# A change to a kernel

A Trainium2 kernel in raw Bass. Each change is traced through the code before it is run; then its result is given, and at the end why.

## The inputs

From the reference program:

~~~python
D_MODEL = 1024
BATCH = 1
SEQ = 256
DEPTH = 1
CHUNK = 64
EPS = 1e-6
GLA_HEADS = 4
GLA_DK = 128
GLA_DV = 128
GLA_LOWRANK = 16
GLA_TAU = 16.0
GLA_QK = GLA_HEADS * GLA_DK
GLA_V = GLA_HEADS * GLA_DV
SGU_GROUPS = 4
SGU_GROUP_DIM = 128
SGU_BLOCK = 128
SGU_W = SGU_GROUPS * SGU_GROUP_DIM
PEER_HEADS = 8
PEER_DKEY = 256
PEER_NKEYS = 128
PEER_TOPK = 16
PEER_EXPERTS = PEER_NKEYS * PEER_NKEYS
PEER_TOKEN_BLOCK = 128
IN_COLS = (GLA_QK, GLA_QK, GLA_V, GLA_V, GLA_LOWRANK, SGU_W, SGU_W, D_MODEL, D_MODEL)
IN_WIDTH = sum(IN_COLS)
ATTN_HEADS = 8
ATTN_QK_DIM = 32
ATTN_V_DIM = 2 * ATTN_QK_DIM
ATTN_WIDTH = ATTN_HEADS * ATTN_V_DIM
Q_BLOCK = 128
SSM_HEADS = 16
SSM_HEAD_DIM = 64
SSM_WIDTH = SSM_HEADS * SSM_HEAD_DIM
SSM_GROUPS = 2
SSM_HEADS_PER_GROUP = SSM_HEADS // SSM_GROUPS
SSM_STATE = 128
CONV_WIDTH = 4
CHUNK_2 = 128
MIX_WIDTH = ATTN_WIDTH + SSM_WIDTH
D_FF = 2816
Q_COLS = ATTN_HEADS * 2 * ATTN_QK_DIM
K_COLS = ATTN_HEADS * 2 * ATTN_QK_DIM
def setup_inputs(seed=0):
    out = dict(first_inputs(seed))
    for name, value in second_inputs(seed + 1).items():
        if name != "x":
            out[name + "_2"] = value
    return out
def setup_inputs(seed=0):
    import zlib
    import numpy as np
    out = dict(_drawn_inputs(seed))
    spreads = {}
    factors = {'gla_norm_g': 7.925,
     'sgu_ln_g': 11.824,
     'sgu_ln_b': 11.82,
     'sgu_b': 8.311,
     'lambda_q1_2': 8.0,
     'lambda_k1_2': 6.248,
     'lambda_k2_2': 45.925,
     'attn_subln_g_2': 3.068,
     'conv_b_2': 3.429,
     'ffn2_post_g_2': 3.571,
     'norm2_g': 2.829}
    for name, (base, spread) in spreads.items():
        noise = np.random.default_rng([zlib.crc32(name.encode()), seed]).standard_normal(out[name].shape)
        drawn = base * np.exp(spread * noise) if base else spread * noise
        out[name] = __import__('jax').numpy.asarray(drawn.astype(out[name].dtype))
    for name, factor in factors.items():
        out[name] = (out[name] * factor).astype(out[name].dtype)
    return out
~~~

## The kernel

This version passes the check below. Parts that the changes do not touch are left out, as marked.

~~~python
import math
from contextlib import ExitStack
import concourse.bass as bass
from concourse import mybir
P = 128
T, D = 256, 1024
NT, NK = T // P, D // P
RING = 3
PART = 1024
ITEM = 2 * PART
NBUF = 3
EPS = 1e-6
GLA_H, GLA_TAU, CH = 4, 16.0, 64
LOWR = 16
PEER_H, TOPK, NKEYS = 8, 16, 128
ONES = 8
# ... lines 17 to 21 left out
AT_H, AT_D, AT_V = 8, 32, 64
LAMBDA_INIT = 0.8 - 0.6 * math.exp(0.0)
SSM_H, SSM_G, SSM_P = 16, 2, 64
XC = 12
CONVW = 4
NORM_PARTS = [2, 2, 2, 2, 4, 2, 4, 2, 4]
# ... lines 28 to 38 left out
S_WA, S_WB, S_WO, S_WQ, S_EXP = (4 * n for n in (10, 11, 12, 14, 18))
# ... lines 40 to 46 left out
S_FFA = S_EXP + 2 * P
S_MIX = S_FFA + 3 * NF
S_XB, S_AQ, S_AK, S_AV, S_ZZ = (S_MIX + 4 * n for n in (0, 3, 4, 5, 6))
S_WM = S_MIX + 32
S_FFB = S_WM + 12
S_END = S_FFB + 3 * NF
COLS = {}
_at = 0
for _name, _n in (("norm1", 8), ("norm2", 8), ("gla", 4), ("ffa", 8), ("mix", 8), ("ffb", 8), ("subln", 1),
                  ("ssm", 8), ("sgub", 4)):
# ... lines 57 to 60 left out
MAIN, USE_PART = [], {}
# ... lines 62 to 72 left out
        USE_PART[name] = _parts - 1
        MAIN.append((name, who))
def _by_feature(a, b, wa, wb):
    _part(), _part(main=a), _use((a, wa)), _part(), _part(main=b), _use((b, wb))
# ... lines 77 to 122 left out
def _feed_forward(base, last):
    _part(), _part(other=("gu_done", base + 1))
    for f in range(NF - 1):
        _part(), _part(other=("gu_done", base + f + 2)), _part(other=("fa_used", (NF - 1) * (base > 0) + f + 1))
    _part(main=last + "3")
    _use(*[(f"{last}{i}", "dve") for i in range(4)])
assert _parts == S_FFA
FFA_COUNT = _counted
# ... lines 131 to 137 stand in the diff
_use(*[(f"ss{i}", "act") for i in range(4, 8)])
for _r in range(4):
# ... lines 140 to 155 left out
for _name, _ in MAIN:
# ... lines 157 to 168 left out
def before_in(ring, n):
    return next((m for m in range(n - 1, -1, -1) if ring[m] == ring[n]), None)
T_PART = {"n1": -3, "ya": S_WA - 9, "yb": S_WA, "mg": S_WO - 1, "n2": S_WQ - 1, "idx": S_G - 2,
          "ffa": S_FFA - 1, "mix": S_MIX - 1, "dtt": S_MIX + 1, "xs": S_AK - 1, "bm": S_AK - 1, "pt": S_WM - 1, "att": S_WM - 1,
          "ssm": S_WM + 2, "ffb": S_FFB - 1}
TSTAGES = [("n1", 4), ("ya", 2), ("yb", 2), ("mg", 4), ("n2", 4), ("idx", 2), ("ffa", 4), ("mix", 4),
           ("dtt", 1), ("xs", 4), ("bm", 1), ("pt", 6), ("att", 2), ("ssm", 4), ("ffb", 4)]
T_AT, _n = {}, 0
# ... lines 177 to 182 stand in the diff
for _name, _k in TSTAGES:
    if _name in STREAMS:
        STREAM_AT[_name] = _n
        _n += _k
def reads_upto(i, who):
    return sum(1 for _, e in MAIN[:i + 1] if e == who)
def program(nc, x, panels1, experts, ffa, panels2, ffb, cols, conv_cols, w_low, w_gate_up, w_sgu, k12, w_dt,
# ... lines 190 to 194 left out
    AX = mybir.AxisListType.X
# ... lines 196 to 198 left out
    with ctx:
        def sb(name, shape, dt=f32):
            return ctx.enter_context(nc.sbuf_tensor(name, shape, dt))
        def sem(name):
            return ctx.enter_context(nc.semaphore(name))
# ... lines 204 to 206 left out
        arena = sb("arena", [P, P * T])
        X = sb("X", [P, NT, D])
# ... lines 209 to 215 left out
        C = sb("C", [P, NCOLS + 3])
        small = sb("small", [P, 24])
        nst = small[:, 0:20].rearrange("p (a n) -> p a n", a=2)
        warm = [small[:, 20 + n:21 + n] for n in range(4)] + [C[:, NCOLS:NCOLS + 1]]
        eps, eps4 = C[:, NCOLS + 1:NCOLS + 2], C[:, NCOLS + 2:NCOLS + 3]
        ps = ctx.enter_context(nc.psum_tensor("ps", [P, 8, 512], f32))
# ... lines 222 to 288 left out
        XN2 = cut(NT, D)
        XRAW = cut(XC, T + CONVW - 1)
        XBC = cut(XC, T)
        Z = cut(NT, D)
        AQ, AK = cut(4, T), cut(4, T)
        AV = cut(NT, 512)
        XS, XD = cut(NT, D), cut(NT, D)
        PR = cut(4, 4, 384)
        AOUT = cut(NT, 512)
        YOFF = cut(D)
# ... lines 299 to 302 left out
        WD = cut(NK, SSM_H)
        DT, DU, AD = cut(NT, SSM_H), cut(NT, SSM_H), cut(NT, SSM_H)
        ECUM = cut(3, SSM_H)
        SMALL = cut(3, SSM_H)
        LAM = cut(4, AT_D)
        LS = cut(8)
        AMAX, ASUM = cut(16, 2), cut(16, 2)
        PG = cut(D)
        SSTATE = cut(2, 512)
        TA0 = cut(SSM_H, P)
        CONV = cut(XC, CONVW + 1)
        DTT = cut(T)
        prf = PR.rearrange("p a b c -> p (a b c)")
        AT = Cut(2048)(24, P)
        at_aout = 2048 + XC * (T + CONVW - 1) + XC * T + 2048 + 2048 + 1024 + 4096 + 6144
        TA = [TA0, Cut(at_aout)(SSM_H, P)]
        W = [XN2.rearrange("p a b -> p (a b)").rearrange("p (h s) -> p h s", h=SSM_H), TA0]
        XDS = Cut(2048)(D)
        XSKIP = XBC[:, 0:8, :].rearrange("p c t -> p (c t)").rearrange("p (a d) -> p a d", a=NT)
        ASQ = prf[:, 3072:4096].rearrange("p (t n) -> p t n", t=NT)
        SSQ = Z
        HID, HAf = sel[:, 0:2], sel[:, 2]
        RSB = YOFF[:, 0:T]
        SQUARES = [Z, Cut(at_aout - 13312)(NT, D)]
        FG = XBC.rearrange("p c t -> p (c t)")[:, 0:D]
        ONE1 = [t[:, SPARE_BUF].rearrange("p (j c) -> p j c", j=ONES) for t in (whi, wlo)]
        ONE2 = raw[:, SPARE_SLOT].rearrange("p (b j c) -> p b j c", b=2, j=ONES)
        slot_ready = [sem(f"slot_ready{s}") for s in range(RING)]
        part_hi, part_lo, part_used = sem("part_hi"), sem("part_lo"), sem("part_used")
        xt_hi, xt_lo, xt_b = sem("xt_hi"), sem("xt_lo"), sem("xt_b")
        x_in = [sem(f"x_in{tt}") for tt in range(NT)]
        cols_in, low_in, consts_in, rows_in = sem("cols_in"), sem("low_in"), sem("consts_in"), sem("rows_in")
        final_in, post_in, mix_in, out_done = sem("final_in"), sem("post_in"), sem("mix_in"), sem("out_done")
        pool_const, pool_const2 = sem("pool_const"), sem("pool_const2")
        dve_step, act_step, dve_hidden = sem("dve_step"), sem("act_step"), sem("dve_hidden")
        main_done = sem("main_done")
        main_read = {"act": sem("main_read_act"), "dve": sem("main_read_dve")}
        t_done = sem("t_done")
        t_read = [sem("t_read_0"), sem("t_read_1")]
        norm_sq, norm_ms, norm_sd, norm_out = sem("norm_sq"), sem("norm_ms"), sem("norm_sd"), sem("norm_out")
        x_new, x_half, x_piece = sem("x_new"), sem("x_half"), sem("x_piece")
        yf_ready, rs_ready, rs_spread = sem("yf_ready"), sem("rs_ready"), sem("rs_spread")
# ... lines 345 to 347 left out
        ya_ready, vn_ready, yb_ready, merged, masked = (sem("ya_ready"), sem("vn_ready"), sem("yb_ready"),
                                                        sem("merged"), sem("masked"))
        top_shift, top_exp, sel_ready = sem("top_shift"), sem("top_exp"), sem("sel_ready")
        hot_ready, one_ready, one_scaled = sem("hot_ready"), sem("one_ready"), sem("one_scaled")
        beside_ones, beside_done = sem("beside_ones"), sem("beside_done")
        gate_mm, gate_out, gate_mul = sem("gate_mm"), sem("gate_out"), sem("gate_mul")
        h_sum, gate_sum = sem("h_sum"), sem("gate_sum")
        h_done, gelu_done, a_ready, a_used = sem("h_done"), sem("gelu_done"), sem("a_ready"), sem("a_used")
# ... lines 356 to 362 stand in the diff
        w_ready, ssm_gated, ssm_sq, ssm_y = sem("w_ready"), sem("ssm_gated"), sem("ssm_sq"), sem("ssm_y")
        def bank(name):
            return ps[:, MAIN_BANK[MAIN_AT[name]]]
        def claim(pe, name):
            i = before_in(MAIN_BANK, MAIN_AT[name])
            if i is not None:
                who = MAIN[i][1]
                pe.wait_ge(main_read[who], reads_upto(i, who))
        def read_out(eng, name):
            i = MAIN_AT[name]
            who = MAIN[i][1]
            eng.wait_ge(main_read[who], reads_upto(i, who))
        def arrived(eng, name):
# ... lines 376 to 387 stand in the diff
                j = i - T_AT[stage]
                if 0 <= j < pairs:
# ... lines 390 to 438 left out
        def _(sp):
# ... lines 440 to 470 left out
            with sp.Fori(0, BESIDE // 4 - 1, 1) as i:
                for s in range(2):
                    slot = ITEM_SLOT[I_G + s]
                    sp.wait_ge(part_lo, i * 4 + (S_G + 2 * s + 2))
                    sp.dma_start(raw[:, slot, :], beside[i * 2 + (2 + s)]).then_inc(slot_ready[slot], 16)
            stream(I_PRE, P - EARLY // 2, experts[EARLY // 2:], S_PRE)
            sp.dma_start(FG, row_post[0:1, :].broadcast_to([P, D])).then_inc(final_in, 16)
            stream(FFA0, FFI, ffa, S_FFA)
            for j in range(FFB0 - MIX0):
# ... lines 480 to 486 stand in the diff
        def _(pool):
            pool.iota(IOTA, pattern=[[1, P]], base=0, channel_multiplier=0,
# ... lines 489 to 508 left out
            for g in range(4):
                pool.affine_select(out=WS[:, g, 0:CH], in_=WS[:, g, 0:CH], compare_op=ALU.is_ge, fill=0.0,
                                   base=CH - 1, pattern=[[0, CH]], channel_multiplier=-1).then_inc(masked, 1)
# ... lines 512 to 534 left out
        def _(pe):
            def transposes(stage, srcs, norm=None, waits=None, pieces=None, scales=None):
                for j in range((len(srcs) + 3) // 4):
                    t_claim(pe, stage, j)
                    if waits is not None:
                        pe.wait_ge(*waits(j))
                    four = list(enumerate(srcs[4 * j:4 * j + 4]))
                    for n, (q, s) in enumerate(four[0::2] + four[1::2]):
                        if norm is not None and j == 0 and n in (0, 2):
                            pe.wait_ge(norm_out, 2 * norm + n // 2 + 1)
                        if pieces is not None and j % 2 == 0 and n in (0, 2):
                            pieces(j + n // 2)
                        if scales is None:
                            last = pe.transpose(t_bank(stage, j)[:, P * q:P * q + P], s, ident[:, :])
                        else:
                            last = pe.matmul(t_bank(stage, j)[:, P * q:P * q + P], s, scales[:, q % 2, :], start=True,
                                             stop=True)
                    last.then_inc(t_done, 1)
            def tiles(src, n):
                return [src[:, tt, P * k:P * k + P] for k in range(n) for tt in range(NT)]
# ... lines 555 to 568 left out
            def u_part(out, p):
                wh = whi[:, buf(p)].rearrange("p (k e) -> p k e", k=NK)
                wl, x3 = low_weights(p).rearrange("p (k e) -> p k e", k=NK), third_acts(p)
                for k in range(NK):
                    chunk_in(k)
                    last = products(out, (wh[:, k], wl[:, k]), (XTh[:, k], XTl[:, k], x3[:, k]), False,
                                    k == 0, k == NK - 1)
                return last
            def u_wide(out, p):
                wh = whi[:, buf(p)].rearrange("p (k e) -> p k e", k=NK)
                wl = wlo[:, buf(p)].rearrange("p (k e) -> p k e", k=NK)
                for k in range(NK):
                    chunk_in(k)
                    if k == NK - 1:
                        pe.matmul(out[:, T:], wl[:, k], XTh[:, k], start=False, stop=False)
                    last = pe.matmul(out, wh[:, k], XT[:, k], start=k == 0, stop=k == NK - 1)
                    if k < NK - 1:
                        pe.matmul(out[:, T:], wl[:, k], XTh[:, k], start=False, stop=False)
                return last
            def v_part(outs, p, acts, start, stop, order=range(4), claims=None):
                last = []
                for i in order:
                    tt, hf = i // 2, i % 2
# ... lines 592 to 636 left out
            def by_feature(names, p):
                for c in range(2 * len(names)):
                    if c % 2 == 0:
                        claim(pe, names[c // 2])
                    pe.wait_ge(part_lo, p + c + 1)
                    u_part(bank(names[c // 2])[:, T * (c % 2):T * (c % 2) + T], p + c)\
                        .then_inc(main_done if c % 2 else part_used, 1)
            def new_stream(stage):
                chunks_of[0] = stage
            def spread_scales(i, out):
                for tt in range(NT):
                    last = pe.matmul(out[:, P * tt:P * tt + P], nst[:, i % 2, 8 + tt:9 + tt].broadcast_to([P, P]),
                                     ident[:, :], start=True, stop=True)
                last.then_inc(rs_spread, 1)
            pe.wait_ge(pool_const, 8)
            transposes("n1", tiles(X, NK), pieces=lambda n: pe.wait_ge(x_in[n % 2], 16))
# ... lines 653 to 714 left out
            transposes("ya", tiles(O, 4))
            by_token(["gb00", "gb01"], 32)
            pe.wait_ge(yb_ready, 1)
            transposes("yb", tiles(SU, 4))
# ... lines 719 to 724 left out
            transposes("mg", tiles(XN, NK), waits=lambda j: (merged, 2 + j // 2 * 2))
# ... lines 726 to 728 left out
            transposes("n2", tiles(X, NK), norm=0, scales=DG)
# ... lines 730 to 817 left out
            for b in range(2):
                pe.wait_ge(part_lo, S_LATE + b + 1)
# ... lines 820 to 822 left out
                    expert(i * UN + (EARLY + s), S_LATE + 2 + 2 * s, s % 2)
            output(P - 2, S_EXP + 2 * P - 2, S_EXP + 2 * P - 1, 0)
# ... lines 825 to 840 stand in the diff
                    last = v_part([bank(name) for name in outs], p, hidden_acts(b), start, stop)
                    if stop:
                        for ins in last:
                            ins.then_inc(main_done, 1)
# ... lines 845 to 849 left out
                def chunk(f, s, start=False):
                    gate_up(f + 1, s0 + 2 + 3 * s, f * 3 + (s0 + 3), (s + 1) % 2, wait_bank=not start,
                            spread=start)
# ... lines 853 to 858 left out
                chunk(NF - 2, 0)
                down(NF - 1, s0 + 3 * NF - 1, s0 + 3 * NF, 1, stop=True)
# ... lines 861 to 867 stand in the diff
            for k in range(NK):
                chunk_in(k)
                c = slice(SSM_H * k, SSM_H * k + P)
# ... lines 871 to 877 stand in the diff
                last = pe.transpose(t_bank("dtt", 0)[:, SSM_H * tt:SSM_H * tt + SSM_H],
                                    DTT[0:SSM_H, P * tt:P * tt + P], ident[0:SSM_H, 0:SSM_H])
# ... lines 880 to 950 left out
            for tt in range(NT):
# ... lines 952 to 956 left out
                last.then_inc(main_done, 1)
            within_tokens(1)
            pe.wait_ge(att_y, 1)
            transposes("att", tiles(AOUT, 4))
            names = [f"wm{i}" for i in range(4)]
            new_stream("att")
            wide_panel(names, S_WM, range(4), claims=True, ends=False)
# ... lines 964 to 970 stand in the diff
        def _(act):
            steps = [0]
            parts = [0]
            def split_to(p):
                for q in range(parts[0], p + 1):
                    round_part(act, q)
                parts[0] = max(parts[0], p + 1)
            def limit(p):
                for end in (S_PRE, S_END):
                    if p < end:
                        return min(p + 2, end - 1)
            def take(name):
                split_to(limit(USE_PART[name]))
                act.wait_ge(main_done, MAIN_AT[name] + 1)
                return bank(name)
            def after(name):
                split_to(limit(USE_PART[name]))
                read_out(act, name)
# ... lines 989 to 991 left out
            def link(ins):
                steps[0] += 1
                ins.then_inc(act_step, 1)
                act.wait_ge(act_step, steps[0])
            def read_done(ins):
                ins.then_inc(main_read["act"], 1)
# ... lines 998 to 1022 left out
            def turned(stage, pairs, dst, gain=None):
                for j in t_mine(1, stage, pairs):
                    turned_pair(stage, j)
                    for q in range(2):
                        k = 2 * j + q
                        last = act.activation(dst[:, k, :], t_bank(stage, j)[:, T * q:T * q + T], ACT.Copy,
                                              scale=1.0 if gain is None else gain(k))
                    last.then_inc(t_read[1], 1)
            def stream_hi(stage, pairs=None):
                c0, gain = STREAMS[stage]
                for j in pairs or range(dict(TSTAGES)[stage]):
                    turned_pair(stage, j)
                    for q in range(2):
                        k = 2 * j + q
                        into = HAh[:, k, :] if stage == "ya" and j == 0 else XTh[:, c0 + k, :]
                        last = act.activation(into, t_bank(stage, j)[:, T * q:T * q + T], ACT.Copy,
                                              scale=col(gain, k) if gain else 1.0)
                    last.then_inc(xt_hi, 1)
# ... lines 1041 to 1073 left out
            def gate_halves(name, dst):
                for hf in range(2):
                    for tt in range(NT):
                        b = take(f"{name}{hf}{tt}")
                        read_done(act.activation(dst[:, tt, 512 * hf:512 * hf + 512], b, ACT.Sigmoid,
                                                 scale=rs1[tt]))
# ... lines 1080 to 1086 left out
            tiles = [X[:, tt, :] for tt in range(NT)]
# ... lines 1088 to 1121 left out
            def gate_scale(g, b):
                act.wait_ge(hot_ready, g + 1)
                for j in range(BY_ACT):
                    last = act.activation(ONE2[:, b, j, :], ONE2[:, b, j, :], ACT.Copy,
                                          scale=gT[:, bass.ds(g * ONES + j, 1)])
                last.then_inc(one_scaled, 1)
# ... lines 1128 to 1181 left out
            split_to(S_FFA + 1)
            warm_root(1)
            stream_hi("ffa")
            split_to(S_FFA + 2)
# ... lines 1186 to 1199 stand in the diff
                    act.activation(HID[:, b, :], HID[:, b, :], ACT.Silu).then_inc(silu_done, 1)
                used = NF - 1 if base else 0
                counted = FFB_COUNT if base else FFA_COUNT
                split_to(s0 + 4)
# ... lines 1204 to 1209 stand in the diff
                        for j in range(3):
                            q = p + j
                            wait_loaded(act, item_of(q), i * 16)
                            if j == 0:
                                act.wait_ge(part_used, f + (counted + 1))
                            elif j == 1:
                                act.wait_ge(gu_done, f + (base + 1))
# ... lines 1217 to 1226 left out
                if not base:
                    split_to(S_MIX + 1)
            feed_forward(S_FFA, 0)
            products_of = lambda name: ([bank(f"{name}{i}") for i in range(4)],
# ... lines 1231 to 1248 stand in the diff
            def to_tokens(j):
                turned_pair("xs", j)
# ... lines 1251 to 1257 stand in the diff
            link(act.activation(DU, DU, ACT.Exp, scale=-1.0))
            act.activation(SMALL[:, 1, :], SMALL[:, 1, :], ACT.Exp)
# ... lines 1260 to 1273 left out
            act.activation(BM, t_bank("bm", 0)[:, 0:2 * P].rearrange("p (g n) -> p g n", g=2), ACT.Copy)\
               .then_inc(t_read[T_AT["bm"] % 2], 1)
            b = take("cum")
            read_done(act.activation(ECUM, b[:, 0:3 * SSM_H].rearrange("p (a h) -> p a h", a=3), ACT.Exp))
            def decays(c):
                for q in range(4):
                    b = take(f"ss{4 * c + q}")
                    read_done(act.activation(W[c][:, 4 * q:4 * q + 4, :], b.rearrange("p (j l) -> p j l", j=4),
# ... lines 1282 to 1287 stand in the diff
                act.wait_ge(att_max, r + 1)
                for i in range(4 * r, 4 * r + 4):
                    g = i % 4
                    for tt, seg in enumerate((slice(0, P), slice(P, 384))):
                        last = act.activation(PR[:, r, g, seg], PR[:, r, g, seg], ACT.Exp, bias=AMAX[:, i, tt:tt + 1],
                                              accum_out=ASUM[:, i, tt:tt + 1])
# ... lines 1294 to 1304 stand in the diff
                read_done(act.activation(SSTATE[:, g, :], b, ACT.Copy))
            z_gate(1)
            warm_root(3)
            for j in t_mine(1, "pt", 6):
                turned_pair("pt", j)
                act.activation(AT[:, 4 * j:4 * j + 4, :], t_bank("pt", j).rearrange("p (a q) -> p a q", a=4),
                               ACT.Copy).then_inc(t_read[1], 1)
# ... lines 1312 to 1328 left out
            stream_hi("ssm")
            norm_stats(6, *products_of("wm"))
# ... lines 1331 to 1342 stand in the diff
            steps = [0]
            parts = [0]
            def split_to(p):
                for q in range(parts[0], p + 1):
                    if not pooled(q):
                        rest_part(dve, q)
                parts[0] = max(parts[0], p + 1)
            def limit(p):
                for end in (S_PRE, S_END):
                    if p < end:
                        return min(p + 2, end - 1)
            def take(name):
                split_to(limit(USE_PART[name]))
                dve.wait_ge(main_done, MAIN_AT[name] + 1)
                return bank(name)
            def after(name):
                split_to(limit(USE_PART[name]))
                read_out(dve, name)
# ... lines 1361 to 1363 left out
            def link(ins):
                steps[0] += 1
                ins.then_inc(dve_step, 1)
                dve.wait_ge(dve_step, steps[0])
            def read_done(ins):
                ins.then_inc(main_read["dve"], 1)
# ... lines 1370 to 1373 left out
            def norm_root(i):
                dve.wait_ge(norm_sd, i + 1)
                link(dve.reciprocal(nst[:, i % 2, 8:10], nst[:, i % 2, 6:8]))
            def pre_norm(i, dst):
                norm_root(i)
                for tt in range(NT):
                    src = X[:, tt, :] if i != 1 else ident[:, :]
                    last = dve.tensor_scalar(dst[:, tt, :], src, nst[:, i % 2, 8 + tt:9 + tt], None, ALU.mult)
                    last.then_inc(norm_out, 1)
            def post_norm(i, names, loads, pieces=None):
                dve.wait_ge(post_in, 16 * loads)
                for n, name in enumerate(names):
                    tt, hf = n // 2, n % 2
                    take(name)
                    dve.wait_ge(norm_sq, sum(NORM_PARTS[:i]) + n + 1)
                    if n == len(names) - 1:
                        norm_join(i)
                    read_done(dve.tensor_tensor(XN2[:, tt, 512 * hf:512 * hf + 512], bank(name),
                                                PG[:, 512 * hf:512 * hf + 512], ALU.mult))
                norm_root(i)
                dve.wait_ge(main_read["dve"], reads_upto(MAIN_AT[names[-1]], "dve"))
                if pieces:
                    for a in range(2):
                        for b in range(2):
                            tt, hf = (b, a) if pieces == "by features" else (a, b)
                            c = slice(512 * hf, 512 * hf + 512)
# ... lines 1400 to 1406 stand in the diff
                    return
                for tt, done in enumerate((x_half, x_new)):
                    dve.scalar_tensor_tensor(X[:, tt, :], XN2[:, tt, :], nst[:, i % 2, 8 + tt:9 + tt], X[:, tt, :],
                                             ALU.mult, ALU.add).then_inc(done, 1)
# ... lines 1411 to 1453 left out
            ffa = C[:, COLS["ffa"][0]:COLS["ffa"][0] + 8]
# ... lines 1455 to 1484 left out
            for n in range(4):
# ... lines 1486 to 1488 left out
                else:
                    for h in range(GLA_H):
                        c = 2 * (GLA_H * (n // 2) + h) + n % 2
                        ins = dve.scalar_tensor_tensor(ST[:, n, h, :], ST[:, n - 1, h, :], DEC[:, c:c + 1],
# ... lines 1493 to 1638 left out
            dve.tensor_copy(i1T, t_bank("idx", 0)[:, 0:T])
            link(dve.tensor_copy(i2T, t_bank("idx", 0)[:, T:2 * T]))
# ... lines 1641 to 1746 left out
            for i in BY_HALF:
                tt, hf = i // 2, i % 2
# ... lines 1749 to 1751 left out
            after("ex3")
            dve.sem_inc(x_new, 1)
            stream_lo("ffa")
            split_to(S_FFA + 2)
# ... lines 1756 to 1786 stand in the diff
                    dve.wait_ge(silu_done, f + (base + 1))
                    dve.tensor_tensor(HAf, HID[:, b, :], HAf, ALU.mult).then_inc(dve_hidden, 1)
                    hidden_step(f, 4)
                    if wait_used:
                        dve.wait_ge(fa_used, f + (used - 1))
                    dve.tensor_copy(HAh[:, b, :], HAf).then_inc(dve_hidden, 1)
# ... lines 1793 to 1805 stand in the diff
                times_up(1, 1, wait_used=False)
                with dve.Fori(1, NF // 2 - 1, 1) as i:
                    for s in range(2):
                        f, p = i * 2 + s, s0 + 2 + 3 * s
                        for j in range(3):
                            q = p + j
                            dve.wait_ge(part_hi, f * 3 + (s0 + 3 + j))
# ... lines 1813 to 1826 left out
            feed_forward(S_FFA, 0)
            dve.wait_ge(mix_in, 16 * 4)
            dve.wait_ge(fa_used, NF - 1)
# ... lines 1830 to 1843 stand in the diff
            dve.sem_inc(t_read[T_AT["dtt"] % 2], 1)
            dve.scalar_tensor_tensor(DU, DT, -1.0, DT, ALU.mult, ALU.max).then_inc(dt_abs, 1)
            link(dve.tensor_scalar(DT, DT, 0.0, None, ALU.max))
# ... lines 1847 to 1854 stand in the diff
                                                       XBC[:, c, :], ALU.mult, ALU.add)
# ... lines 1856 to 1864 stand in the diff
            ins = dve.scalar_tensor_tensor(AD, DT, -1.0, SMALL[:, 1, :].unsqueeze(1).broadcast_to([P, NT, SSM_H]),
                                           ALU.mult, ALU.mult)
            ins.then_inc(ad_ready, 1)
# ... lines 1868 to 1874 stand in the diff
                dve.tensor_tensor(TA[c], MGT.unsqueeze(1).broadcast_to([P, SSM_H, P]),
                                  AD[:, c, :].unsqueeze(2).broadcast_to([P, SSM_H, P]), ALU.mult).then_inc(ta_ready, 1)
# ... lines 1877 to 1884 stand in the diff
                    w = W[c][:, 8 * g:8 * g + 8, :]
                    dve.tensor_tensor(w, w, CB[:, 2 * c + g, :].unsqueeze(1).broadcast_to([P, 8, P]), ALU.mult)\
                       .then_inc(w_ready, 1)
# ... lines 1888 to 1902 left out
            for c in range(2):
                ins = dve.tensor_tensor(by_head(XSKIP[:, c, :]), by_head(XS[:, c, :]), over_head(SMALL[:, 2, :]), ALU.mult)
# ... lines 1905 to 1921 left out
            def normalise(r):
# ... lines 1923 to 1925 left out
                second = ASUM[:, four, :].rearrange("p (h b) t -> p h b t", b=2)[:, :, 1, :]
# ... lines 1927 to 1933 left out
                for i in (4 * r, 4 * r + 2):
                    for tt, seg in enumerate(segs):
                        p1 = PR[:, r, i % 4, seg]
                        ins = dve.scalar_tensor_tensor(p1, p1, ASUM[:, i, tt:tt + 1], PR[:, r, i % 4 + 1, seg],
# ... lines 1938 to 1975 left out
            for tt in range(NT):
                b = take(f"ao{tt}")
                ins = dve.tensor_tensor(AOUT[:, tt, :].rearrange("p (h v) -> p h v", h=AT_H),
# ... lines 1979 to 1995 left out
                    dve.tensor_scalar(y, y, rs[:, 2 * tt + g:2 * tt + g + 1], None, ALU.mult).then_inc(ssm_y, 1)
            split_to(S_WM + 4)
# ... lines 1998 to 2006 stand in the diff
    import numpy as np
    import concourse.bacc as bacc
# ... lines 2009 to 2018 left out
    def features(v, n):
# ... lines 2020 to 2046 left out
    conv_cols = np.concatenate([a["conv_w_2"][0].reshape(CONVW, XC, P).transpose(2, 1, 0),
# ... lines 2048 to 2069 left out
~~~

## The check

Each version is built for the chip and then run in the instruction-level simulator with its race detector on. The run must end, and the outputs must be finite and agree with the reference within bounds. A version can fail by a data race, a semaphore race, a deadlock, NaN or inf, wrong values, a read of memory that it has not written, or a refusal by the build. The simulator fills memory that was never written with NaN and refuses most reads of bytes that still belong to an earlier tile. The race detector takes semaphore waits and drains, with what follows from them, as order. Queue order serves between TensorE's matmuls and transposes, except in the row-tile case below; on another engine it does not order a compute instruction's write after an earlier compute instruction's read, whatever the distance. It also counts as data races, when nothing orders them, two engines on one PSUM bank and 32-partition quadrant, reads included; two matmuls from different row tiles of one tiling mode into one bank and quadrant; and two Pool instructions in which different Q7 cores both read or both write the same 16 partitions, the cores being counted from each operand's start partition. A wait on an engine's compute instruction covers its earlier compute instructions. Most reads of SBUF or PSUM bytes last written under another tensor's name are refused, padding included.

## Change 1, to the kernel above

~~~diff
--- before.py
+++ after.py
@@ -131,7 +131,7 @@
 _feed_forward(0, "fa")
 _use(("dt", "dve"))
 for _j in range(3):
-    _by_feature(f"xb{2 * _j}", f"xb{2 * _j + 1}", "act", "act")
+    _by_feature(f"xb{2 * _j}", f"xb{2 * _j + 1}", "dve", "dve")
 _by_feature("aq0", "aq1", "dve", "dve")
 _use(("cum", "act"), *[(f"ss{i}", "act") for i in range(4)], ("cb", "dve"))
 _by_feature("ak0", "ak1", "dve", "dve")
@@ -177,6 +177,12 @@
 for _name, _k in TSTAGES:
     T_AT[_name] = _n
     _n += _k
+FOUR_BANKS = {"n1", "ya", "yb", "mg", "n2", "ffa", "mix", "ffb"}
+T_BANK = []
+for _name, _k in TSTAGES:
+    for _j in range(_k):
+        _i = T_AT[_name] + _j
+        T_BANK.append((6, 7, 4, 5)[(_j + 2 * (_name == "yb")) % 4] if _name in FOUR_BANKS else 6 + _i % 2)
 STREAMS = {"n1": (0, "norm1"), "ya": (0, "gla"), "yb": (4, None), "mg": (0, None), "n2": (0, "norm2"),
            "ffa": (0, "ffa"), "mix": (0, "mix"), "att": (0, "subln"), "ssm": (0, "ssm"), "ffb": (0, "ffb")}
 STREAM_AT, _n = {}, 0
@@ -356,7 +362,7 @@
         small_split = sem("small_split")
         gu_done, silu_done, fa_ready, fa_used = sem("gu_done"), sem("silu_done"), sem("fa_ready"), sem("fa_used")
         dt_abs, dt_ln, ad_ready = sem("dt_abs"), sem("dt_ln"), sem("ad_ready")
-        xraw_in, conv_out, conv_silu = sem("xraw_in"), sem("conv_out"), sem("conv_silu")
+        xraw_in, conv_begun, conv_out, conv_silu = sem("xraw_in"), sem("conv_begun"), sem("conv_out"), sem("conv_silu")
         lam_sum, lam_exp = sem("lam_sum"), sem("lam_exp")
         att_max, att_exp, att_a, att_y = sem("att_max"), sem("att_exp"), sem("att_a"), sem("att_y")
         ta_ready, xd_ready, xds_ready, att_sq = sem("ta_ready"), sem("xd_ready"), sem("xds_ready"), sem("att_sq")
@@ -376,12 +382,10 @@
             eng.wait_ge(main_done, MAIN_AT[name] + 1)
             return bank(name)
         def t_bank(stage, j):
-            i = T_AT[stage] + j
-            return ps[:, (6, 7, 4, 5)[i % 4] if i < T_AT["idx"] else 6 + i % 2]
+            return ps[:, T_BANK[T_AT[stage] + j]]
         def t_claim(pe, stage, j):
-            i = T_AT[stage] + j
-            i -= 4 if i < T_AT["idx"] + 2 else 2
-            if i >= 0:
+            i = before_in(T_BANK, T_AT[stage] + j)
+            if i is not None:
                 t_read_wait(pe, i)
         def t_read_wait(eng, i):
             for stage, pairs in TSTAGES:
@@ -480,7 +484,7 @@
                 load(MIX0 + j, panels2[j])
             stream(FFB0, FFI, ffb, S_FFB)
             for tt in range(NT):
-                sp.wait_ge(x_piece, 4 + 2 * tt + 1)
+                sp.wait_ge(x_piece, 8 + 2 * tt + 1)
                 sp.dma_start(out[0, P * tt:P * tt + P, 0:512], X[:, tt, 0:512]).then_inc(out_done, 16)
             sp.wait_ge(out_done, 16 * 2 * NT)
         @block.gpsimd
@@ -825,16 +829,20 @@
             output(P - 1, S_EXP + 2 * P - 1, S_EXP + 2 * P, 1, stop=True)
             def feed_forward(s0, base, outs):
                 fb = base
+                def scales():
+                    pe.wait_ge(rs_ready, 4 if base else 2)
+                    spread_scales(1, bank(outs[3]))
                 def gate_up(f, p, lo, b, wait_bank=True, spread=False):
+                    if spread and base:
+                        scales()
                     pe.wait_ge(part_lo, lo)
                     if wait_bank:
                         pe.wait_ge(fa_ready, f + (fb - 1))
-                    u_wide(ps[:, 4 + 2 * b], p).then_inc(part_used, 1)
-                    if spread:
-                        pe.wait_ge(rs_ready, 3 if base else 2)
-                        spread_scales(1, bank(outs[3]))
+                    u_wide(ps[:, 6 - 2 * b], p).then_inc(part_used, 1)
+                    if spread and not base:
+                        scales()
                     pe.wait_ge(part_lo, lo + 1)
-                    u_wide(ps[:, 5 + 2 * b], p + 1).then_inc(gu_done, 1)
+                    u_wide(ps[:, 7 - 2 * b], p + 1).then_inc(gu_done, 1)
                 def down(f, p, lo, b, start=False, stop=False):
                     pe.wait_ge(part_lo, lo)
                     pe.wait_ge(fa_ready, f + (fb + 1))
@@ -861,7 +869,7 @@
             transposes("ffa", tiles(X, NK), pieces=lambda n: read_out(pe, f"ex{BY_HALF[n]}"))
             new_stream("ffa")
             feed_forward(S_FFA, 0, [f"fa{i}" for i in range(4)])
-            transposes("mix", tiles(XN2, NK), norm=1)
+            transposes("mix", tiles(X, NK), pieces=lambda n: pe.wait_ge(x_piece, n + 1))
             new_stream("mix")
             pe.wait_ge(small_split, 2)
             claim(pe, "dt")
@@ -871,7 +879,14 @@
                 last = products(bank("dt")[:, 0:T], (HAh[:, 0, c], HAl[:, 0, c]),
                                 (XTh[:, k], XTl[:, k], XTh[:, k]), False, k == 0, k == NK - 1)
             last.then_inc(main_done, 1)
-            by_feature(["xb0"], S_XB)
+            claim(pe, "xb0")
+            claim(pe, "xb2")
+            for c in range(2):
+                pe.wait_ge(part_lo, S_XB + c + 1)
+                u_part(bank("xb0")[:, T * c:T * c + T], S_XB + c).then_inc(main_done if c else part_used, 1)
+                if c == 0:
+                    pe.wait_ge(rs_ready, 3)
+                    spread_scales(1, bank("xb2"))
             read_out(pe, "dt")
             t_claim(pe, "dtt", 0)
             for tt in range(NT):
@@ -964,7 +979,7 @@
             transposes("ssm", tiles(XS, NK), pieces=lambda n: pe.wait_ge(ssm_y, n + 1))
             new_stream("ssm")
             wide_panel(names, S_WM + 4, range(NK), start=False)
-            transposes("ffb", tiles(X, NK), pieces=lambda n: pe.wait_ge(x_piece, n + 1))
+            transposes("ffb", tiles(X, NK), pieces=lambda n: pe.wait_ge(x_piece, 4 + n + 1))
             new_stream("ffb")
             feed_forward(S_FFB, NF, [f"fb{i}" for i in range(4)])
         @block.scalar
@@ -1186,14 +1201,16 @@
             norm_squares(2, tiles, [lambda: read_out(act, "ex1"), lambda: read_out(act, "ex3")])
             norm_squares(3, [XN2[:, tt, :] for tt in range(NT)], [lambda: act.wait_ge(yf_ready, 1), lambda: act.wait_ge(yf_ready, 2)])
             norm_roots(2)
+            split_to(S_FFA + 3)
             norm_roots(3)
-            act.dma_start(PG, row_post[1:2, :].broadcast_to([P, D])).then_inc(post_in, 16)
-            act.dma_start(WD, w_dt).then_inc(mix_in, 16)
-            act.dma_start(CONV, conv_cols).then_inc(mix_in, 16)
-            act.dma_start(SMALL, row_small.rearrange("(o a) n -> o a n", o=1).broadcast_to([P, 3, SSM_H]))\
-               .then_inc(mix_in, 16)
-            act.dma_start(LAM, row_lam.rearrange("(o a) n -> o a n", o=1).broadcast_to([P, 4, AT_D]))\
-               .then_inc(mix_in, 16)
+            def mixing_loads():
+                act.dma_start(PG, row_post[1:2, :].broadcast_to([P, D])).then_inc(post_in, 16)
+                act.dma_start(WD, w_dt).then_inc(mix_in, 16)
+                act.dma_start(CONV, conv_cols).then_inc(mix_in, 16)
+                act.dma_start(SMALL, row_small.rearrange("(o a) n -> o a n", o=1).broadcast_to([P, 3, SSM_H]))\
+                   .then_inc(mix_in, 16)
+                act.dma_start(LAM, row_lam.rearrange("(o a) n -> o a n", o=1).broadcast_to([P, 4, AT_D]))\
+                   .then_inc(mix_in, 16)
             def feed_forward(s0, base):
                 def silu(f, b):
                     act.wait_ge(gate_sum, f + (base + 1))
@@ -1204,6 +1221,10 @@
                 silu(0, 0)
                 split_to(s0 + 7)
                 silu(1, 1)
+                if base:
+                    act.dma_start(PG, row_post[3:4, :].broadcast_to([P, D])).then_inc(post_in, 16)
+                else:
+                    mixing_loads()
                 with act.Fori(1, NF // 2 - 1, 1) as i:
                     for s in range(2):
                         f, p = i * 2 + s, s0 + 2 + 3 * s
@@ -1231,18 +1252,16 @@
                                         [lambda i=i: take(f"{name}{i}") for i in range(4)])
             warm_root(2)
             norm_stats(4, *products_of("fa"))
+            stream_hi("mix")
             norm_stats(5, tiles, [lambda: act.wait_ge(x_half, 2), lambda: act.wait_ge(x_new, 4)])
             act.dma_start(PG, row_post[2:3, :].broadcast_to([P, D])).then_inc(post_in, 16)
-            stream_hi("mix")
             def conv_first(j):
-                b = take(f"xb{j}")
-                act.activation(XRAW[:, 2 * j:2 * j + 2, CONVW - 1:], b.rearrange("p (c t) -> p c t", c=2), ACT.Copy)\
-                   .then_inc(xraw_in, 1)
-                for q in range(2):
-                    c = 2 * j + q
-                    last = act.activation(XBC[:, c, :], b[:, T * q:T * q + T], ACT.Identity,
+                split_to(limit(USE_PART[f"xb{j}"]))
+                act.wait_ge(xraw_in, j + 1)
+                for c in range(2 * j, 2 * j + 2):
+                    last = act.activation(XBC[:, c, :], XRAW[:, c, CONVW - 1:], ACT.Identity,
                                           scale=CONV[:, c, CONVW - 1:CONVW], bias=CONV[:, c, CONVW:CONVW + 1])
-                read_done(last)
+                last.then_inc(conv_begun, 1)
             def conv_act(j):
                 act.wait_ge(conv_out, j + 1)
                 act.activation(XBC[:, 2 * j:2 * j + 2, :], XBC[:, 2 * j:2 * j + 2, :], ACT.Silu).then_inc(conv_silu, 1)
@@ -1251,7 +1270,6 @@
                 b = t_bank("xs", j).rearrange("p (k t n) -> p t k n", k=2, t=NT)
                 dst = XS[:, :, T * j:T * j + T].rearrange("p t (k n) -> p t k n", k=2)
                 act.activation(dst, b, ACT.Copy).then_inc(t_read[(T_AT["xs"] + j) % 2], 1)
-            act.wait_ge(pool_const2, 9)
             conv_first(0)
             split_to(S_XB + 4)
             act.wait_ge(dt_abs, 1)
@@ -1282,6 +1300,8 @@
                                              ACT.Exp))
             decays(0)
             decays(1)
+            rs5 = [nst[:, 1, 8 + tt:9 + tt] for tt in range(NT)]
+            act.wait_ge(rs_ready, 3)
             split_to(S_AV + 1)
             for r in range(4):
                 split_to(S_AV + r + 2 + (r == 3))
@@ -1294,11 +1314,11 @@
                 last.then_inc(att_exp, 1)
             for tt in range(NT):
                 b = take(f"av{tt}")
-                read_done(act.activation(AV[:, tt, :], b, ACT.Copy))
+                read_done(act.activation(AV[:, tt, :], b, ACT.Copy, scale=rs5[tt]))
             def z_gate(j):
                 for tt in range(NT):
                     b = take(f"zz{2 * j + tt}")
-                    read_done(act.activation(Z[:, tt, 512 * j:512 * j + 512], b, ACT.Silu))
+                    read_done(act.activation(Z[:, tt, 512 * j:512 * j + 512], b, ACT.Silu, scale=rs5[tt]))
             z_gate(0)
             for g in range(2):
                 b = take(f"st{g}")
@@ -1331,12 +1351,11 @@
             stream_hi("ffb")
             split_to(S_FFB + 2)
             norm_stats(7, tiles, [lambda: act.wait_ge(x_half, 3), lambda: act.wait_ge(x_new, 5)])
-            act.dma_start(PG, row_post[3:4, :].broadcast_to([P, D])).then_inc(post_in, 16)
             feed_forward(S_FFB, NF)
             warm_root(1)
             norm_stats(8, *products_of("fb"))
             for hf in range(2):
-                act.wait_ge(x_piece, 4 + 2 * hf + 2)
+                act.wait_ge(x_piece, 8 + 2 * hf + 2)
                 act.dma_start(out[0, P * hf:P * hf + P, 512:D], X[:, hf, 512:D]).then_inc(out_done, 16)
         @block.vector
         def _(dve):
@@ -1400,7 +1419,7 @@
                             dve.scalar_tensor_tensor(X[:, tt, c], XN2[:, tt, c], nst[:, i % 2, 8 + tt:9 + tt],
                                                      X[:, tt, c], ALU.mult, ALU.add).then_inc(x_piece, 1)
                 if pieces == "by features":
-                    dve.wait_ge(x_piece, 4)
+                    dve.wait_ge(x_piece, 4 if i == 4 else 8)
                     dve.sem_inc(x_half, 1)
                     dve.sem_inc(x_new, 1)
                 if pieces:
@@ -1756,31 +1775,34 @@
             dve.wait_ge(final_in, 16)
             for tt in range(NT):
                 dve.tensor_tensor(XN2[:, tt, :], X[:, tt, :], FG, ALU.mult).then_inc(yf_ready, 1)
-            norm_root(2)
-            mean, first, second = nst[:, 1, 4:6], nst[:, 0, 8:10], nst[:, 1, 8:10]
-            link(dve.tensor_tensor(mean, first, first, ALU.mult))
-            dve.wait_ge(norm_sq, sum(NORM_PARTS[:4]))
-            dve.tensor_tensor(mean, mean, nst[:, 1, 0:2], ALU.mult).then_inc(norm_ms, 1)
-            norm_root(3)
-            dve.tensor_tensor(second, second, first, ALU.mult).then_inc(rs_ready, 1)
-            for tt, done in enumerate((x_half, x_new)):
-                dve.tensor_scalar(X[:, tt, :], XN2[:, tt, :], nst[:, 0, 8 + tt:9 + tt], None, ALU.mult)\
-                   .then_inc(done, 1)
+            def first_scales():
+                norm_root(2)
+                mean, first, second = nst[:, 1, 4:6], nst[:, 0, 8:10], nst[:, 1, 8:10]
+                link(dve.tensor_tensor(mean, first, first, ALU.mult))
+                dve.wait_ge(norm_sq, sum(NORM_PARTS[:4]))
+                dve.tensor_tensor(mean, mean, nst[:, 1, 0:2], ALU.mult).then_inc(norm_ms, 1)
+                norm_root(3)
+                dve.tensor_tensor(second, second, first, ALU.mult).then_inc(rs_ready, 1)
             def feed_forward(s0, base):
                 used = NF - 1 if base else 0
                 def hidden_step(f, n):
                     dve.wait_ge(dve_hidden, f * 5 + (2 * P + 5 * base - EARLY + n))
+                def gate_reduce(f, b):
+                    dve.wait_ge(gu_done, f + (base + 1))
+                    dve.tensor_reduce(HID[:, b, :], ps[:, 6 - 2 * b].rearrange("p (a t) -> p t a", a=2), AX, ALU.add)\
+                       .then_inc(dve_hidden, 1)
+                def gate_scale(f, b, scales=RSB):
+                    hidden_step(f, 1)
+                    dve.tensor_tensor(HID[:, b, :], HID[:, b, :], scales, ALU.mult).then_inc(gate_sum, 1)
                 def gate_add(f, b):
-                    dve.wait_ge(gu_done, f + (base + 1))
-                    dve.tensor_reduce(HID[:, b, :], ps[:, 4 + 2 * b].rearrange("p (a t) -> p t a", a=2), AX, ALU.add)\
-                       .then_inc(dve_hidden, 1)
-                    hidden_step(f, 1)
-                    dve.tensor_tensor(HID[:, b, :], HID[:, b, :], RSB, ALU.mult).then_inc(gate_sum, 1)
-                def times_up(f, b, wait_used=True):
+                    gate_reduce(f, b)
+                    gate_scale(f, b)
+                def up_reduce(f, b, wait_used=True):
                     if wait_used or f or base:
                         dve.wait_ge(fa_ready, f + base)
-                    dve.tensor_reduce(HAf, ps[:, 5 + 2 * b].rearrange("p (a t) -> p t a", a=2), AX, ALU.add)\
+                    dve.tensor_reduce(HAf, ps[:, 7 - 2 * b].rearrange("p (a t) -> p t a", a=2), AX, ALU.add)\
                        .then_inc(dve_hidden, 1)
+                def up_scale(f, b, wait_used=True):
                     hidden_step(f, 2)
                     dve.tensor_tensor(HAf, HAf, RSB, ALU.mult).then_inc(dve_hidden, 1)
                     hidden_step(f, 3)
@@ -1793,13 +1815,29 @@
                     hidden_step(f, 5)
                     dve.tensor_tensor(HAl[:, b, :], HAf, HAh[:, b, :].bitcast(f32), ALU.subtract)\
                        .then_inc(fa_ready, 1)
-                split_to(s0 + 3)
-                dve.wait_ge(rs_spread, 3 if base else 2)
-                link(dve.tensor_copy(RSB, bank("fb3" if base else "fa3")[:, 0:T]))
+                def times_up(f, b, wait_used=True):
+                    up_reduce(f, b, wait_used)
+                    up_scale(f, b, wait_used)
                 split_to(s0 + 2)
-                gate_add(0, 0)
+                if base:
+                    norm_root(7)
+                    dve.sem_inc(rs_ready, 1)
+                    split_to(s0 + 3)
+                gate_reduce(0, 0)
+                up_reduce(0, 0, wait_used=False)
+                if not base:
+                    first_scales()
+                    split_to(s0 + 3)
+                dve.wait_ge(rs_spread, 4 if base else 2)
+                spread = bank("fb3" if base else "fa3")[:, 0:T]
+                gate_scale(0, 0, spread)
+                link(dve.tensor_copy(RSB, spread))
+                up_scale(0, 0, wait_used=False)
                 split_to(s0 + 4)
-                times_up(0, 0, wait_used=False)
+                if not base:
+                    for tt, done in enumerate((x_half, x_new)):
+                        dve.tensor_scalar(X[:, tt, :], XN2[:, tt, :], nst[:, 0, 8 + tt:9 + tt], None, ALU.mult)\
+                           .then_inc(done, 1)
                 split_to(s0 + 5)
                 gate_add(1, 1)
                 split_to(s0 + 7)
@@ -1830,14 +1868,16 @@
             small_parts(WD, 2)
             dve.wait_ge(x_half, 1)
             dve.wait_ge(x_new, 3)
-            post_norm(4, [f"fa{i}" for i in range(4)], 1)
-            dve.wait_ge(x_half, 2)
-            dve.wait_ge(x_new, 4)
-            pre_norm(5, XN2)
+            post_norm(4, [f"fa{i}" for i in range(4)], 1, pieces="by features")
             stream_lo("mix")
+            norm_root(5)
+            dve.sem_inc(rs_ready, 1)
+            split_to(S_XB + 2)
+            dve.wait_ge(rs_spread, 3)
+            link(dve.tensor_copy(RSB, bank("xb2")[:, 0:T]))
             dve.wait_ge(mix_in, 16 * 4)
             b = take("dt")
-            read_done(dve.tensor_copy(DTT[0:SSM_H, :], b[0:SSM_H, 0:T]))
+            read_done(dve.tensor_tensor(DTT[0:SSM_H, :], b[0:SSM_H, 0:T], RSB[0:SSM_H, :], ALU.mult))
             turned_pair("dtt", 0)
             link(dve.tensor_tensor(DT, t_bank("dtt", 0)[:, 0:2 * SSM_H].rearrange("p (t h) -> p t h", t=NT),
                                    SMALL[:, 0, :].unsqueeze(1).broadcast_to([P, NT, SSM_H]), ALU.add))
@@ -1847,8 +1887,15 @@
             lam = LAM.rearrange("p (a b) n -> p a b n", a=2)
             link(dve.tensor_tensor(lam[:, :, 0, :], lam[:, :, 0, :], lam[:, :, 1, :], ALU.mult))
             dve.tensor_reduce(LS[:, 0:2], lam[:, :, 0, :], AX, ALU.add).then_inc(lam_sum, 1)
+            two = RSB.unsqueeze(1).broadcast_to([P, 2, T])
+            def conv_rows(j):
+                b = take(f"xb{j}")
+                dve.tensor_tensor(XRAW[:, 2 * j:2 * j + 2, CONVW - 1:], b.rearrange("p (c t) -> p c t", c=2), two,
+                                  ALU.mult).then_inc(xraw_in, 1)
+                dve.wait_ge(xraw_in, j + 1)
+                dve.sem_inc(main_read["dve"], 1)
             def conv(j):
-                after(f"xb{j}")
+                dve.wait_ge(conv_begun, j + 1)
                 for w in range(CONVW - 1):
                     for c in range(2 * j, 2 * j + 2):
                         ins = dve.scalar_tensor_tensor(XBC[:, c, :], XRAW[:, c, w:w + T], CONV[:, c, w:w + 1],
@@ -1856,9 +1903,8 @@
                     if w < CONVW - 2:
                         link(ins)
                 ins.then_inc(conv_out, 1)
-            dve.wait_ge(pool_const2, 3)
-            split_to(S_XB + 4)
-            conv(0)
+            dve.wait_ge(pool_const2, 9)
+            conv_rows(0)
             split_to(S_XB + 5)
             dve.wait_ge(dt_ln, 1)
             link(dve.tensor_tensor(DT, DT, DU, ALU.add))
@@ -1868,7 +1914,9 @@
             dve.wait_ge(lam_exp, 1)
             link(dve.tensor_tensor(LS[:, 4:5], LS[:, 3:4], LS[:, 2:3], ALU.subtract))
             link(dve.tensor_scalar(LS[:, 5:6], LS[:, 4:5], -LAMBDA_INIT, None, ALU.add))
+            conv(0)
             for j in range(1, 6):
+                conv_rows(j)
                 conv(j)
             for c in range(2):
                 split_to(S_AQ + 2 + c)
@@ -1877,8 +1925,8 @@
             def heads(name, dst, scale):
                 for j in range(2):
                     b = take(f"{name}{j}")
-                    read_done(dve.tensor_scalar(dst[:, 2 * j:2 * j + 2, :], b.rearrange("p (c t) -> p c t", c=2),
-                                                scale, None, ALU.mult))
+                    read_done(dve.scalar_tensor_tensor(dst[:, 2 * j:2 * j + 2, :], b.rearrange("p (c t) -> p c t", c=2),
+                                                       scale, two, ALU.mult, ALU.mult))
             def weights(c):
                 after(f"ss{4 * c + 3}")
                 for g in range(2):
@@ -1998,9 +2046,6 @@
             stream_lo("ssm")
             post_norm(6, [f"wm{i}" for i in range(4)], 2, pieces="by features")
             stream_lo("ffb")
-            split_to(S_FFB + 2)
-            norm_root(7)
-            dve.sem_inc(rs_ready, 1)
             feed_forward(S_FFB, NF)
             post_norm(8, [f"fb{i}" for i in range(4)], 3, pieces="by tokens")
 def kernel(**inputs):
~~~

### Trace

1. The diff, hunk by hunk.
- `_by_feature(... "dve", "dve")`: the readers of xb0..xb5 move from act to dve in MAIN.
- `FOUR_BANKS`, `T_BANK`, `t_bank`, `t_claim`: ffa, mix and ffb transposes use banks 6,7,4,5.
- New semaphore `conv_begun`.
- `x_piece` targets in sp, act and PE rise by 4.
- PE `feed_forward`: gate/up banks become 6-2b and 7-2b; the scale spread moves.
- Mix transposes read X; the xb0 block spreads norm 5 into the bank of xb2.
- act: `split_to(S_FFA + 3)`, `mixing_loads`, a later PG load, `conv_first` from XRAW, `scale=rs5[tt]`.
- dve: `first_scales`, reordered f=0, post_norm 4 by features, RSB for norm 5, `conv_rows`, `heads` times `two`.

2. Transpose banks. T_AT: n1 0, ya 4, yb 6, mg 8, n2 12, idx 16, ffa 18, mix 22, dtt 26, xs 27, bm 31, pt 32, att 38, ssm 40, ffb 44. Up to 17 the new banks equal the old: yb gets (4,5) through `2 * (_name == "yb")`, idx 6,7. dtt at 26 is bank 6, and `before_in` finds 22, mix pair 0; xs0 at 27 finds 23. ffb pair 2 at 46 finds 24. The claims follow real predecessors among transposes.

3. Does gate 0 overwrite an unread transpose? ffa pair 0 is in bank 6, and gate 0 (b=0) now writes bank 6. `u_wide` calls `chunk_in(k)` before `XT[:, k]`, and both halves of chunk 0 were produced from bank 6. Up 0 in bank 7 comes after gate 0 has consumed all eight chunks. Gate 1 in banks 4,5 likewise. The body of `chunk_in` is left out, but the operands read at k require both halves.

4. Mix transposes now reach banks 4,5. Their last FFN use is f=21, b=1. `down` waits `fa_ready, f + (fb + 1)`, which follows dve's reduces, and precedes the transposes on PE. Does a MAIN product such as dt take bank 4 or 5 before pairs 2 and 3 are read? MAIN_BANK is in left-out lines, so this stays open. For ffb, `x_piece` 5 comes after post_norm 6 has read every wm bank.

5. Does f=0 deadlock? dve does `gate_reduce(0, 0)`, waiting gu_done 1, before `first_scales`, while PE's `scales()` waits rs_ready 2. `chunk` calls `gate_up(f + 1, ..., spread=start)`, so the spread belongs to f=1. gu_done 1 comes from the earlier gate_up(0), which has no spread. For base 0 PE then runs gate 1 and waits rs_ready 2; dve reduces f=0, then makes the scales. No cycle there.

6. act's `split_to(S_FFA + 3)` before norm_roots(3): with three buffers, that part reuses the one of S_FFA, released by gate 0's part_used. Gate 0 needs only parts that dve split earlier with `split_to(S_FFA + 2)`. act then does norm_roots(3), dve finishes, PE spreads, and `rs_spread` 2 is met. For base=22, dve does norm_root(7), incs rs_ready to 4, then `split_to(s0 + 3)`; act's s0+3 and s0+4 need gate 0 and up 0 consumed, both before `scales()`. It closes.

7. `dve_hidden` for f=0: gate_reduce gives 1, up_reduce 2, the RSB product 3, HID*HAf 4, the HAh copy 5. Five per f as before, all from one engine in order. `gate_scale(0, 0, spread)` reads PSUM bank fa3 with SBUF HID, one PSUM input. `down(0)` writes fa3 only after fa_ready, later on dve than both spread reads.

8. X is rewritten after up_scale(0). Reader act is finished, since `norm_root(2)` waits norm_sd. PE's ffa transposes are finished, since stream_lo needed them. The yf reads of X lie before act's norm_squares(3), which `norm_sq` covers. `x_half` 1 and `x_new` 3 are waited before post_norm 4.

9. x_piece: post_norm 4 gives 1..4 as (tt0,h0),(tt1,h0),(tt0,h1),(tt1,h1). Mix transposes wait 1,2 at j=0 and 3,4 at j=2; four[0::2] is tt0, so n=2 is tt1. Norm 6 gives 5..8, which ffb waits for. Norm 8 by tokens gives 9..12; sp waits 9 and 11, act 10 and 12. The join `dve.wait_ge(x_piece, 4 if i == 4 else 8)` then raises x_half to 2 and x_new to 4, which norm_stats(5) awaits. The reload of PG row 2 follows that wait.

10. The norm 5 exchange. act: stream_hi mix, norm_stats(5), conv_first(0), whose split goes to USE_PART[xb0]+2 = S_MIX+3. dve: stream_lo, norm_root(5), rs_ready 3, `split_to(S_XB + 2)`, rs_spread 3. PE: dt, xb0 first half (part S_XB, part_used), then rs_ready 3. act's S_MIX+3 needs S_XB used, which precedes PE's rs_ready wait; dve's S_XB+2 needs act's split, made before the xraw_in wait. No cycle.

11. Spreading into xb2's bank: `claim(pe, "xb2")` waits for its previous MAIN reader. dve copies the bank to RSB with `link`, then reads dt; PE's `read_out(pe, "dt")` comes before xb1 and xb2 are computed. Ordered.

12. conv_rows: PSUM times SBUF `two` is legal. The write into XRAW follows `pool_const2, 9`; main_read is raised after `xraw_in`, so the read is complete. act's reads of XRAW wait xraw_in, dve's `conv` waits conv_begun before XBC. CONV on act needs mix_in: dve waited 64 before xraw_in. MAIN order dt, xb0..5, aq0 equals dve's read order.

13. Could act's conv_first(1) precede lam_exp? dve now runs conv_rows(1) after `lam_exp`, and act's conv_first(1) waits xraw_in 2. A cycle would need act to place conv_first(1) before lam_exp; lines 1260-1273 are left out. The printed exponentials of dt and SMALL lead into that place, so a lambda exponential beside them would be safe. Open, not shown to fail.

14. Values. Every product of the unnormalised mix stream is scaled once: dt, xb by RSB, aq and ak by `two`, av and zz by rs5. The rs5 reads follow `rs_ready, 3`; norm_root(7) rewrites those columns only after act's later norm_sd. RSB lies in YOFF; its last read is in ak, and the writers of YOFF are in left-out lines.

15. PG row 3 moves after norm_stats(7), which already waits x_new 5, so post_norm 6 has read PG; post_norm 8 waits 48. mixing_loads go later, before act's FFN loop, and their first use waits mix_in 64.

16. Forecast: no printed line yields a fault. The riskiest new access is the mix transposes' use of banks 4,5, closed on the gate/up side by `fa_ready, f + (fb + 1)`; MAIN's banks and act's order around lam_exp leave a remainder, a data race or a deadlock. A pass is the more likely result.

Verdict before the run: it passes the check (chance of passing: 70 in 100).

### Result

The version failed with a data race.

~~~text
RaceCondition: Single-core race (core 0)
READ(arena) without proper synchronization with prior op WRITE(arena) which is DVE instruction #1616, but this READ is only synchronized with DVE instructions through #1610.
Prior Instruction I-9017 : DVE TensorTensor out=[dt.float32@arena_set+23588:[[32768, 128], [1, 2048]]] in=[dt.float32@arena_set+26532:[[32768, 128], [0, 16], [1, 128]], dt.float32@arena_set+27252:[[32768, 128], [1, 16], [0, 128]]] op=AluOpType.mult  update:S[ta_ready]++1
Current Instruction I-9019 : DVE TensorScalarPtr wait:S[main_done]>=80 out=[dt.float32@arena_set+10276:[[32768, 128], [1, 512]]] in=[dt.float32@ps_set+1536:[[4096, 128], [1, 512]], 0.1767766952966369, dt.float32@arena_set+24612:[[32768, 128], [0, 2], [1, 256]]] op0=AluOpType.mult reverse0=False op1=AluOpType.mult reverse1=False apply_transpose=False is_tensor_scalar_addr=False is_scalar_tensor_tensor=True is_tensor_tensor_scan=False negate_second_output=False  update:S[main_read_dve]++1
~~~

## Trying a fix

The DVE write fills arena 23588 to 25635: the product with `AD[:, c, :]` into `TA[1]`, cut at `at_aout` = 23588. The DVE read is `heads`: it writes `AQ` at 10276 and reads `two` at 24612. `AOUT` takes 1024 from 23588, so `YOFF`, and with it `RSB`, starts at 24612, inside `TA[1]`. No wait separates them, and a wait would only deliver decay inputs instead of norm 5 scales to aq and ak. The change made `RSB` live past `TA[1]` through `two`. The scales need columns that nothing else uses until both `heads` calls end. Moving `TA[1]` later would touch the `ss` order; a fresh cut behind `DTT` also covers every other use of `RSB`. Counting from `AD` at 27252, `DTT` ends at 31992, so 256 more fit in 32768.

~~~diff
--- before.py
+++ after.py
@@ -329,5 +329,5 @@
         SSQ = Z
         HID, HAf = sel[:, 0:2], sel[:, 2]
-        RSB = YOFF[:, 0:T]
+        RSB = cut(T)
         SQUARES = [Z, Cut(at_aout - 13312)(NT, D)]
         FG = XBC.rearrange("p c t -> p (c t)")[:, 0:D]
~~~

`RSB` then occupies 31992 to 32247, apart from `TA[1]`, `YOFF`, `TA0` and `DTT`, so its values last through aq and ak. The total stays below 32768. The new risk is an alias of that tail in a left-out line, or an expert-phase read there not finished before the first copy; the wait after ex3 likely covers it. Later faults in left-out places, such as the act order around `lam_exp`, may still show. A pass is more likely than not. Chance of passing: 72 in 100.

The patched version passed the check.

The run confirms that the norm 5 scales now last through aq and ak; the patched version was not run on a chip. The patch cures the fault. It adds no wait and gives up only 256 arena columns. The count in the try is 16 columns too high: the message's operand at 27252 is `AD[:, 1, :]`, since the write goes to `TA[1]`, so `AD` itself starts at 27236. By the printed cuts `DTT` then ends at 31976 and `RSB` occupies 31976 to 32231, still apart from those tensors and inside 32768. That nothing else writes those columns while `RSB` holds its scales rested on left-out lines, and the pass bears it out only for this check. `SSTATE` would likely serve too: act writes it after its `att_max` waits, whose increments are left out.

## Why change 1 failed

Two rules decide it. A value in a shared arena lasts only until the next write to its columns, whatever name that write goes by. And queue order on the Vector engine does not make a read after a write safe: the message shows it, and the Trainium skill's VectorE page says it of a chip.

Before the change `heads` multiplied by a plain scalar, and the printed uses of `RSB` lay in the feed-forward stages, so the overlap was harmless.

A chip would be harmed too: the scales are overwritten in program order (not run).

The trace in hindsight. Step 14 went wrong. It noted "RSB lies in YOFF; its last read is in ak, and the writers of YOFF are in left-out lines", and so passed over a printed writer. `TA = [TA0, Cut(at_aout)(SSM_H, P)]` and `dve.tensor_tensor(TA[c], ...)` both stand in the code, and so does the order: the `TA[c]` loop after `conv(j)`, then `heads`. The step looked for YOFF by name and not by address. Its claim that aq and ak are scaled by `two` fails with it, since `two` no longer held the scales there. Step 16's "no printed line yields a fault" is false for the same reason, and the riskiest new access was the late read of `two`, not banks 4 and 5.

Step 12 moved on from `two` after checking only that it is a legal operand. The doubts left by steps 4 and 13 name lines that the patched version also has, and that version passed the check, so neither is a fault there. The transpose indices of step 2 and the five `dve_hidden` steps of step 7 hold on a recount.

To carry over. When a change keeps a value in a shared arena alive longer, add up its column range and compare it with every tensor written between the copy and the last read, under its own name or an alias, those cut from an absolute offset included.
